# Normed projections, banded attention with meta tokens, gated mixing, output projection

A Trainium2 kernel in raw Bass, and a series of changes to it. Each change is traced through the code, then its result is given.

The kernel takes the sequence in two halves of 512 rows; each half transposes and normalises its frames, projects K, V and Q, then runs four groups of banded attention, pooling and gating into `mixed`. Weights and activations are split into a high and a low part, the scalar engine making the high part and the vector engine the remainder, so that the tensor engine adds three products per tile. The output projection then runs in two passes of seven block products each, which the vector engine combines from PSUM banks with residual rows loaded by DMA. Every engine has its own instruction queue, and explicit semaphore counts such as `s_blk`, `s_wh`, `s_qsd` and `s_p1` order their accesses to shared SBUF buffers and PSUM banks.

## The inputs

The reference program's inputs, by name, type and shape:

~~~text
x: float32 [1, 1024, 2048]
meta_tokens: float32 [16, 2048]
norm_g: float32 [1, 2048]
w_in: float32 [1, 2048, 4352]
pool_w: float32 [1, 4, 256, 256]
pool_scale: float32 [1, 1024]
q_norm_g: float32 [1, 64]
k_norm_g: float32 [1, 64]
sinks: float32 [1, 16]
w_out: float32 [1, 2048, 2048]
~~~

## The kernel

This version passes the check below. Parts that the changes do not touch are left out, as marked.

~~~python
from contextlib import ExitStack
import concourse.bass as bass
from concourse import mybir
P = 128
D = 2048
KT = D // P
META = 16
SEQ = 1024
HALF = 512
HALVES = SEQ // HALF
COLS = META + HALF
SUB = 272
ROW, META_AT = 576, 48
SPANS = ((slice(0, SUB), slice(SUB, COLS)), (slice(META, COLS),))
SPANS_BY = (0, 2, 3)
CHUNK = 64
NCH = HALF // CHUNK
HD = 64
PAIRS = 8
KVH = 2
GROUPS = 4
QUAD = 4
BAND = META + CHUNK
KEYS = BAND + CHUNK
EPS = 1e-6
MASKED = -1e30
ONE = 1
BLK = 512
TILE_BLKS = 4
RAW = 4
SPLIT = 4
LEAD = 3
KV_BLKS = 2 * TILE_BLKS
Q_BLKS = PAIRS * TILE_BLKS
G_BLKS = 6 * TILE_BLKS
IN_BLKS = KV_BLKS + Q_BLKS + GROUPS * G_BLKS
ROWT = HALF // P
UNITS = 4
FIRST_SPLITS = ({0: (0,), 3: (1, 2), 7: (3, 4), 11: (5, 6), 15: (7,)},
                {3: (3,), 7: (4,), 11: (5, 6), 15: (7,)})
FIRST_LOADS = ((0, 2), (2, 4), (4, 8), (8, 12), (12, 16))
Q4, P1, Q5, P2, Q6, Q7, Q3 = range(7)
HK = KT // 2
PASSES = 2
PASS = 7 * HK
OUT_AT = HALVES * IN_BLKS
OUT_BLKS = PASSES * PASS
T4, T5, T6, T7 = range(4)
A1_AT = (7, 8, 10, 12, 19, 21, 22, 24)
RES21, RES11, RES22, RES12 = 13, 17, 29, 45
C_ID, C_BLK, C_MASK = 0, 128, 256
C_INVW = C_MASK + KEYS
C_EPS = C_INVW + GROUPS
C_N = C_EPS + 1
V_SCALE, V_SINK, V_GQ, V_GK, V_G = 0, 8, 16, 17, 18
V_N = V_G + KT
PAD = 324
def hymba_layer(nc, xcat, norm_g, w_in, w_out, pool_w, vecs, consts, out):
    f32, f32r, bf16 = mybir.dt.float32, mybir.dt.float32r, mybir.dt.bfloat16
    ACT = mybir.ActivationFunctionType
    ALU = mybir.AluOpType
    AX = mybir.AxisListType
    ctx = ExitStack()
    with ctx:
        def sb(name, shape, dt=f32):
            return ctx.enter_context(nc.sbuf_tensor(name, shape, dt))
        def sem(name):
            return ctx.enter_context(nc.semaphore(name))
        mx0 = nc.dram_tensor("mx0", (KT, P, HALF), f32).ap()
        wsum = nc.dram_tensor("wsum", (4, PASSES, D // 2, BLK), f32).ap()
# ... lines 71 to 83 left out
        def sbi(name, shape, dt=f32):
            return inner.enter_context(nc.sbuf_tensor(name, shape, dt))
# ... lines 86 to 131 left out
        def x_tile(h, r, k):
            if h == 0:
                t = 4 * r + k // 4
            else:
                t = 2 * (k // 4) + r % 2 + HK * (r // 2)
            return mixed[:, t, k % 4 * P:(k % 4 + 1) * P]
        def x_rows(h, r):
            if h == 0:
                return mixed[:, 4 * r:4 * r + 4, :]
            t = r % 2 + HK * (r // 2)
            return mixed[:, t:t + 7:2, :]
        rb, gate_t, r_eps = row_buf[:, 0:COLS], row_buf[:, COLS:COLS + HALF], row_buf[:, COLS:2 * COLS]
        junk = row_buf[:, 0:D // 2].bitcast(bf16)
        def act_cols(k, c):
            at = slice(META_AT + c.start, META_AT + c.stop)
            return act_h[:, k, at], act_l[:, k, at]
# ... lines 148 to 168 left out
        R = [ctx.enter_context(nc.psum_tensor(f"R{i}", [P, BLK], f32)) for i in range(3)]
        S = ctx.enter_context(nc.psum_tensor("S", [P, 2, BLK], f32))
        PT = ctx.enter_context(nc.psum_tensor("PT", [P, BLK], f32))
        OP = ctx.enter_context(nc.psum_tensor("OP", [P, 2, BLK], f32))
        O, PM = OP[:, 0, :], OP[:, 1, :]
        KB, VB = ((R[0], R[1]), (PM,)), ((R[2], O), (R[0],))
        PVB = (((R[2], R[0]), (R[1], R[2])), ((R[2],), (R[1],)))
        OV = OP[:, :, :].rearrange("p b (c s n) -> p (b c) s n", c=2, s=2)
        QB = [S[:, 0, :]] + [(R[1][:, :], R[0][:, :], O)[t % 3] for t in range(PAIRS - 1)]
        FB = ([S[:, 0, :], S[:, 1, :], PT[:, :], PM[:, :]], [S[:, 0, :], S[:, 1, :], O])
        YB = ([R[0][:, :], S[:, 0, :], S[:, 1, :], O], [R[1][:, :], R[2][:, :], PT[:, :], PM])
# ... lines 180 to 295 left out
        ME = [ONE + 2 * GROUPS * (h + 1) for h in range(HALVES)]
        OE = [ONE + GROUPS * UNITS * (h + 1) for h in range(HALVES)]
        OUT_UNITS = HALVES * GROUPS * UNITS
        def left_tile(j, k):
            return {Q4: mixed[:, HK + k, :], P1: a1[:, k, :], Q5: s5[:, k, :], P2: a1[:, HK + k, :],
                    Q6: s6[:, k, :], Q7: mixed[:, k, :], Q3: s3[:, k, :]}[j]
        def product_done(eng, h, n):
            eng.wait_ge(s_blk, ONE + h * IN_BLKS + n + TILE_BLKS)
        def x_turn(h, k):
            return 1 + h * KT + k
        def span_banks(h, banks):
            return [(bank[:, 0:c.stop - c.start], c) for bank, c in zip(banks, SPANS[h])]
        def own_part(bank, c):
            lo = max(c.start, META)
            return bank[:, lo - c.start:], slice(lo - META, c.stop - META)
        @block.sync
        def _(sp):
            def load_block(n, slot, src, free=True):
                if free:
                    sp.wait_ge(s_wl, ONE + n - RAW + 1)
                sp.dma_start(raw[:, slot, :], src).then_inc(s_raw[slot], 16)
            def first_frames(i):
                k0, k1 = FIRST_LOADS[i]
                lo, hi = k0 % 4 * P, (k1 - 1) % 4 * P + P
                sp.dma_start(mixed[:, k0 // 4:KT:4, lo:hi],
                             xcat[META:META + HALF, k0 * P:k1 * P].rearrange("(r p) c -> p r c", p=P)).then_inc(s_xf[i], 16)
            def first_block(n, free=True):
                load_block(n, n % RAW, w_in[TILE_BLKS * (n % 2) + n // 2, :, :], free)
            def spill(q):
                sp.wait_ge(s_me, ONE + 2 * (q + 1))
                sp.wait_ge(s_oe, ONE + UNITS * (q + 1))
                for t in (2 * q, HK + 2 * q):
                    sp.dma_start(mx0[t:t + 2, :, :].rearrange("k p c -> p k c"), mixed[:, t:t + 2, :]).then_inc(s_sp, 16)
# ... lines 329 to 363 left out
                def group(g):
                    sp.wait_ge(s_pwl, ONE + h * GROUPS + g)
                    sp.dma_start(pw_raw.rearrange("p (a c) -> p a c", a=2),
                                 pool_w[g, :, :].rearrange("(a p) c -> p a c", p=P)).then_inc(s_pw, 16)
                    for b in range(G_BLKS):
                        n = KV_BLKS + Q_BLKS + g * G_BLKS + b
                        load_block(h0 + n, b % RAW, w_in[n, :, :])
                        if h == 0 and g and b == 6:
                            spill(g - 1)
                        if h == 0 and g and b == 14:
                            next_frames(g - 1)
# ... lines 375 to 380 left out
            def residual(dst, half, r, col, signal):
                sp.dma_start(dst[:, r, :], xcat[META + half * HALF + r * P:META + half * HALF + (r + 1) * P,
                                                col * BLK:(col + 1) * BLK]).then_inc(signal, 16)
# ... lines 384 to 428 left out
        def _(pool):
# ... lines 430 to 454 left out
            WSUMS = ((T5, "B11", False), (T5, "B12", True), (T6, T5, False), (T6, "B22", True),
# ... lines 456 to 502 left out
        def _(act):
            def copy(dst, src):
                return nc.scalar.activation(dst, src, ACT.Copy)
            def split_high(n4, off):
                slot = off % RAW
                act.wait_ge(s_raw[slot], 16 * (n4 + off // RAW + 1))
                if not (isinstance(n4, int) and n4 == 0 and off < SPLIT):
                    act.wait_ge(s_blk, ONE + n4 * RAW + (off - SPLIT + 1))
                copy(wh[:, slot, :], raw[:, slot, :]).then_inc(s_wh, 1)
            def first_stats(h, r):
                rows = x_rows(h, r)
                nc.scalar.activation(junk.rearrange("p (k c) -> p k c", c=BLK), rows, ACT.Square,
                                     accum_out=xss[:, r:r + 1]).then_inc(s_xsq, 1)
                act.wait_ge(s_xsq, h * ROWT + r + 1)
                root(P, r)
            def root(rows, col):
                nc.scalar.activation(xsd[0:rows, col:col + 1], xss[0:rows, col:col + 1], ACT.Sqrt,
                                     scale=1.0 / D, bias=eps[0:rows, :]).then_inc(s_xsd, 1)
            def x_high(h, k):
                act.wait_ge(s_xt, x_turn(h, k) + 1)
                if h:
                    act.wait_ge(s_blk, ONE + IN_BLKS - TILE_BLKS + k // 4 + 1)
                nc.scalar.activation(act_cols(k, slice(META, COLS))[0], FB[h][k % len(FB[h])], ACT.Copy,
                                     scale=vec[:, V_G + k:V_G + k + 1]).then_inc(s_xh, 1)
            eps = cst[:, C_EPS:C_EPS + 1]
            act.wait_ge(s_init, 1)
            nc.scalar.activation(junk[:, 0:1], kT[:, 0:1], ACT.Sqrt).then_inc(s_table, 1)
            act.wait_ge(s_table, 1)
            act.wait_ge(s_vec, 16)
            act.wait_ge(s_xg, 1)
            copy(act_cols(slice(0, KT), slice(0, META))[0], meta_g).then_inc(s_xh, 1)
            for h in range(HALVES):
                h4 = h * IN_BLKS // RAW
# ... lines 536 to 551 left out
                else:
                    copy(kT[:, 0:CHUNK], kT[:, HALF:HALF + CHUNK]).then_inc(s_kd, 1)
                    copy(vT[:, 0:CHUNK], vT[:, HALF:HALF + CHUNK]).then_inc(s_kd, 1)
                act.wait_ge(s_mix, ONE + h * GROUPS * 2)
                copy(ones_r, cst[:, C_BLK:C_BLK + P]).then_inc(s_ones, 1)
                for s in range(5, KV_BLKS):
                    split_high(h4, s + LEAD)
                    if s < 7:
                        first_stats(h, s - 3)
                if h == 0:
                    act.wait_ge(s_xm, 1)
                    root(META, ROWT)
                else:
                    act.wait_ge(s_me, ME[0])
                    act.wait_ge(s_oe, OE[0])
                def r_columns():
                    act.wait_ge(s_xrs, (2, 3)[h])
                    for r in range(ROWT):
                        copy(r_col[:, r, :], xrs[:, r:r + 1].to_broadcast([P, P])).then_inc(s_rc, 1)
                        nc.scalar.activation(e_col[:, r, :], xsd[:, r:r + 1].to_broadcast([P, P]), ACT.Square,
                                             scale=EPS ** 0.5).then_inc(s_rc, 1)
                    if h == 0:
                        copy(r_meta, xrs[0:META, ROWT:ROWT + 1].to_broadcast([META, P])).then_inc(s_rc, 1)
                        nc.scalar.activation(e_meta, xsd[0:META, ROWT:ROWT + 1].to_broadcast([META, P]), ACT.Square,
                                             scale=EPS ** 0.5).then_inc(s_rc, 1)
                def r_rows():
                    act.wait_ge(s_rt, h + 1)
# ... lines 579 to 584 left out
                def k_square():
                    act.wait_ge(s_blk, ONE + h * IN_BLKS + KV_BLKS - 1)
                    for bank, c in span_banks(h, KB[h]):
                        copy(k_own[:, c], bank).then_inc(s_ke, 1)
                    for bank, c in span_banks(h, KB[h]):
                        for dst in (k_sq, k_sqh):
                            nc.scalar.activation(dst[:, c], bank, ACT.Square).then_inc(s_ksq, 1)
                def k_sqrt():
                    c = slice(SPANS[h][0].start, COLS)
                    act.wait_ge(s_km, SPANS_BY[h + 1])
                    nc.scalar.activation(k_rs[:, c], k_rs[:, c], ACT.Sqrt).then_inc(s_ksd, len(SPANS[h]))
                r_columns()
                def v_all_out():
                    act.wait_ge(s_vt, h + 1)
                    copy(vm_all, R[2][0:META, 0:P]).then_inc(s_va, 1)
                    copy(v_all, S[:, :, :].rearrange("p b (c n) -> p (b c) n", c=4)).then_inc(s_va, 1)
                def k_band():
                    act.wait_ge(s_kn, h + 1)
                    for e in range(KVH):
                        src = slice(e * HD, (e + 1) * HD)
                        for band, dst in ((band_h, slice(0, HD)), (band_h, slice(HD, P))):
                            kb = band[dst, e, :].rearrange("p (c n) -> p c n", n=BAND)
                            copy(kb[:, :, 0:CHUNK],
                                 kT[src, :].rearrange("p (c n) -> p c n", n=CHUNK)).then_inc(s_kbh, 1)
                            copy(kb[:, :, CHUNK:BAND],
                                 k_meta[src, :].unsqueeze(1).to_broadcast([HD, NCH + 1, META])).then_inc(s_kbh, 1)
                def v_operand(e):
                    act.wait_ge(s_o, ONE + (h * KVH + e) * 2 * UNITS)
                    copy(v_s[:, :, 0, :], v_all[:, :, e * HD:(e + 1) * HD]).then_inc(s_vh, 1)
                    for at in (0, 32):
                        copy(vm[at:at + META, 0, :], vm_all[:, e * HD:(e + 1) * HD]).then_inc(s_vh, 1)
                def q_square(t):
                    product_done(act, h, KV_BLKS + t * TILE_BLKS)
                    if t >= 2:
                        act.wait_ge(s_qss, h * PAIRS + t - 1)
                    for dst in (q_sq[t % 2], q_sqh[t % 2]):
                        nc.scalar.activation(dst, QB[t], ACT.Square).then_inc(s_qsq, 1)
                def q_sqrt(t):
                    if t >= 2:
                        act.wait_ge(s_qn, h * PAIRS + t - 1)
                    act.wait_ge(s_qm, h * PAIRS + t + 1)
                    nc.scalar.activation(q_rs[t % 2], q_rs[t % 2], ACT.Sqrt).then_inc(s_qsd, 1)
                for s in range(Q_BLKS + 1):
                    if s and s % 4 == 0:
# ... lines 629 to 636 left out
                        k_sqrt()
                    if s > 4 and s % 4 == 1:
                        q_sqrt(s // 4 - 1)
                    if s == 10:
                        v_all_out()
                    if s == 18:
                        k_band()
                    if s == 23:
                        v_operand(0)
                q_sqrt(PAIRS - 1)
                act.wait_ge(s_qn, (h + 1) * PAIRS - 1)
                def mix_high(n):
                    p, s = divmod(n, PASS)
                    j, k = divmod(s, HK)
                    if n < 2:
                        act.wait_ge(s_s, ONE + OUT_UNITS)
                    elif n < 4:
                        act.wait_ge(s_o, ONE + OUT_UNITS)
                    else:
                        act.wait_ge(s_blk, ONE + OUT_AT + n - 3)
                    if p == 0:
                        if j == Q4:
                            act.wait_ge(s_oe, OE[1] - (UNITS if k < 6 else 0))
                        elif j in (P1, P2):
                            act.wait_ge(s_a1[k // 2], 16 * (1 + (j == P2)))
                        else:
                            act.wait_ge({Q5: s_s5, Q6: s_s6, Q7: s_s7, Q3: s_s3}[j], k + 1)
                    copy(mix_h[n % 4], left_tile(j, k)).then_inc(s_mh, 1)
                def group(g):
                    G = h * GROUPS + g
                    n0 = KV_BLKS + Q_BLKS + g * G_BLKS
                    n4 = h4 + (KV_BLKS + Q_BLKS) // RAW + g * (G_BLKS // RAW)
                    def qdiag(u):
                        act.wait_ge(s_s, ONE + G * UNITS + u)
                        q = mixed[:, bass.ds(PAIRS + g * 2 + u // 2, 1),
                                  (u % 2) * 256:(u % 2) * 256 + 256].rearrange(
                                      "p a (c t) -> p (a c) t", t=CHUNK)
                        copy(qs[0:HD, :, 0, :], q[0:HD]).then_inc(s_qdh, 1)
                        copy(qs[0:HD, :, 1, :], q[HD:P]).then_inc(s_qdh, 1)
                        copy(qs[HD:P, :, 1, :], q[HD:P]).then_inc(s_qdh, 1)
                    def exps(u):
                        act.wait_ge(s_nm, G * UNITS + u + 1)
                        sink = vec[:, bass.ds(V_SINK + g * 2 + u // 2, 1)]
                        for c in range(QUAD):
                            nc.scalar.activation(
                                prob[:, c, :], S[:, c // 2, (c % 2) * KEYS:(c % 2 + 1) * KEYS], ACT.Exp,
                                bias=nmax[:, c:c + 1], accum_out=den[:, c:c + 1]).then_inc(s_ex, 1)
                        nc.scalar.activation(esink[:, :], nmax[:, :], ACT.Exp, bias=sink).then_inc(s_ex, 1)
                    def p_high(u):
                        act.wait_ge(s_tp, ONE + G * UNITS + u + 1)
# ... lines 687 to 692 left out
                    def o_low(u):
                        act.wait_ge(s_o, ONE + G * UNITS + u + 1)
                        act.wait_ge(s_oe, ONE + G * UNITS + u)
                        copy(o_part[:, :].rearrange("p (c n) -> p c n", c=QUAD), OV[HD:P, :, 0, :]).then_inc(s_ol, 1)
                    def gate_tanh(n, bank):
                        act.wait_ge(s_gv[n], ONE + G + 1)
                        if n:
                            act.wait_ge(s_gt[n - 1], ONE + G + 1)
                        else:
                            act.wait_ge(s_gt[3], ONE + G)
                        nc.scalar.activation(gate_t, gate[n], ACT.Tanh, scale=0.5).then_inc(s_ge[n], 1)
                    def pv_out(jj):
                        product_done(act, h, n0 + 8 + 4 * jj)
                        act.wait_ge(s_dl, ONE + G * 2)
                        for bank, c in span_banks(h, PVB[h][jj]):
                            ins = copy(pv[jj][:, c], bank)
                        if h:
                            ins = copy(pv[jj][:, 0:META].unsqueeze(1), pv_last[:, bass.ds(g * 2 + jj, 1), :])
                        ins.then_inc(s_pve, 1)
                    def d_high(jj):
                        act.wait_ge(s_d, ONE + G * 2 + jj + 1)
                        act.wait_ge(s_mix, ONE + G * 2)
                        copy(d_h[:, jj, :], pv[jj][:, META:COLS]).then_inc(s_dh, 1)
                    def pw_high():
                        act.wait_ge(s_pw, 16 * (G + 1))
                        act.wait_ge(s_mix, ONE + G * 2)
                        copy(pw_h[:, :], pw_raw).then_inc(s_pwh, 1)
# ... lines 720 to 731 left out
                    todo[24].append((gate_tanh, 3, R[1]))
                    if isinstance(g, int) and g == 2:
                        todo[2].append((v_operand, 1))
                    if isinstance(g, int) and g == 3:
                        if h == 0:
                            todo[22].insert(0, (x_high, 1, 0))
                            todo[23].insert(0, (x_high, 1, 1))
                        else:
                            for n, s in enumerate((21, 22, 24)):
                                todo[s].insert(0, (mix_high, n))
                    for s in range(G_BLKS + 1):
                        if s == 12:
                            pv_out(0)
                        elif s == 16:
                            pv_out(1)
                        if s < G_BLKS:
                            split_high(n4, s + LEAD)
                        for f, *a in todo[s]:
                            f(*a)
                with act.Fori(0, 2) as g:
                    group(g)
                act.wait_ge(s_qn, (h + 1) * PAIRS)
                group(2)
                group(3)
            def first_product_out(p, r):
                act.wait_ge(s_blk, ONE + OUT_AT + p * PASS + 2 * HK)
                if p:
                    act.wait_ge(s_qp, ROWT * p)
                    act.wait_ge(s_q5, ROWT * p)
                    act.wait_ge(s_cp, ROWT * p)
                copy(p1[:, r, :], YB[(7 * p + P1) % 2][r]).then_inc(s_p1, 1)
            for n in range(OUT_BLKS):
                p, s = divmod(n, PASS)
                if n + LEAD < OUT_BLKS:
                    split_high(OUT_AT // RAW, n + LEAD)
                    mix_high(n + LEAD)
                if 2 * HK <= s < 2 * HK + ROWT:
                    first_product_out(p, s - 2 * HK)
        @block.vector
        def _(dve):
            def sub(dst, a, b):
                return nc.vector.tensor_tensor(dst, a, b, ALU.subtract)
            def split_low(n4, off):
                slot = off % RAW
                dve.wait_ge(s_wh, n4 * RAW + off + 1)
                sub(wl[:, slot, :], raw[:, slot, :], wh[:, slot, :]).then_inc(s_wl, 1)
            def x_low(h, k):
                dve.wait_ge(s_xh, x_turn(h, k) + 1)
                high, low = act_cols(k, slice(META, COLS))
                nc.vector.scalar_tensor_tensor(low, FB[h][k % len(FB[h])], vec[:, V_G + k:V_G + k + 1], high,
                                               ALU.mult, ALU.subtract).then_inc(s_xl, 1)
            dve.wait_ge(s_vec, 16)
            dve.wait_ge(s_xt, 1)
            nc.vector.tensor_tensor(meta_g, R[2][:, 0:KT * META].rearrange("p (k c) -> p k c", c=META),
                                    vec[:, V_G:V_G + KT].unsqueeze(2).to_broadcast([P, KT, META]),
                                    ALU.mult).then_inc(s_xg, 1)
            nc.vector.tensor_scalar(gq8[:, :], vec[:, V_GQ:V_GQ + 1], HD ** -0.5, None, ALU.mult).then_inc(s_gq, 1)
            nc.vector.tensor_scalar(hscale[:, :], vec[:, V_SCALE:V_SCALE + PAIRS], 0.5, None, ALU.mult).then_inc(s_gq, 1)
            dve.wait_ge(s_xh, 1)
            meta_h, meta_l = act_cols(slice(0, KT), slice(0, META))
            sub(meta_l, meta_g, meta_h).then_inc(s_xl, 1)
            for h in range(HALVES):
                h4 = h * IN_BLKS // RAW
# ... lines 795 to 798 left out
                        split_low(h4, off)
                if h == 0:
                    nc.vector.tensor_tensor(meta_sq, x_meta, x_meta, ALU.mult).then_inc(s_xmm, 1)
                    dve.wait_ge(s_xmm, 1)
                    nc.vector.tensor_reduce(xss[0:META, ROWT:ROWT + 1], meta_sq, AX.X, ALU.add).then_inc(s_xm, 1)
                    dve.wait_ge(s_gq, 2)
                    dve.wait_ge(s_init, 5)
                for s in range(5, KV_BLKS):
                    split_low(h4, s + LEAD)
                dve.wait_ge(s_xsd, (ROWT + 1, 2 * ROWT + 1)[h])
                nc.vector.reciprocal(xrs[:, 0:ROWT], xsd[:, 0:ROWT]).then_inc(s_xrs, 1)
                if h == 0:
                    nc.vector.reciprocal(xrs[0:META, ROWT:ROWT + 1], xsd[0:META, ROWT:ROWT + 1]).then_inc(s_xrs, 1)
                def k_square_low():
                    for n, c in enumerate(SPANS[h]):
                        dve.wait_ge(s_ksq, 2 * (SPANS_BY[h] + n + 1))
                        sub(k_sql[:, c], k_sq[:, c], k_sqh[:, c]).then_inc(s_ksl, 1)
                def k_mean():
                    dve.wait_ge(s_rb, (4, 6)[h])
                    dve.wait_ge(s_kss, h + 1)
                    for bank, c in span_banks(h, (PT, PM)):
                        nc.vector.scalar_tensor_tensor(k_rs[:, c], bank, 1.0 / HD, r_eps[:, c],
                                                       ALU.mult, ALU.add).then_inc(s_km, 1)
                def v_out():
                    if h:
# ... lines 824 to 835 left out
                    nc.vector.reciprocal(k_rs[:, c], k_rs[:, c]).then_inc(s_krs, 1)
                    dve.wait_ge(s_krs, h + 1)
                    if h == 0:
                        nc.vector.scalar_tensor_tensor(k_meta[:, :], k_own[:, 0:META], gk,
                                                       k_rs[:, 0:META], ALU.mult, ALU.mult)
                    else:
                        dve.wait_ge(s_kd, 1)
                    nc.vector.scalar_tensor_tensor(kT[:, CHUNK:CHUNK + HALF], k_own[:, META:COLS], gk,
                                                   k_rs[:, META:COLS], ALU.mult, ALU.mult).then_inc(s_kn, 1)
                def k_band():
                    for e in range(KVH):
                        src = slice(e * HD, (e + 1) * HD)
                        high = band_h[src, e, :].rearrange("p (c n) -> p c n", n=BAND)
                        dve.wait_ge(s_kbh, 8 * h + (2, 8)[e])
                        for dst in (slice(0, HD), slice(HD, P)):
                            low = band_x[dst, e, :].rearrange("p (c n) -> p c n", n=BAND)
                            sub(low[:, :, 0:CHUNK], kT[src, :].rearrange("p (c n) -> p c n", n=CHUNK),
                                high[:, :, 0:CHUNK])
                            ins = sub(low[:, :, CHUNK:BAND],
                                      k_meta[src, :].unsqueeze(1).to_broadcast([HD, NCH + 1, META]),
                                      high[:, :, CHUNK:BAND])
                    ins.then_inc(s_kbl, 1)
                def v_operand(e):
                    dve.wait_ge(s_vh, 3 * (h * KVH + e + 1))
                    sub(v_s[:, :, 1, :], v_all[:, :, e * HD:(e + 1) * HD], v_s[:, :, 0, :])
                    sub(vm[64:64 + META, 0, :], vm_all[:, e * HD:(e + 1) * HD], vm[0:META, 0, :]).then_inc(s_vl, 1)
                def square_low(t):
                    dve.wait_ge(s_qsq, 2 * (h * PAIRS + t + 1))
                    sub(q_sql[t % 2], q_sq[t % 2], q_sqh[t % 2]).then_inc(s_qsl, 1)
                def q_mean(t):
                    dve.wait_ge(s_qss, h * PAIRS + t + 1)
                    nc.vector.scalar_tensor_tensor(q_rs[t % 2], (PT, PM)[t % 2][:, :], 1.0 / HD, r_eps[:, META:COLS],
                                                   ALU.mult, ALU.add).then_inc(s_qm, 1)
                def q_norm(t):
                    n = h * PAIRS + t
                    dve.wait_ge(s_qsd, n + 1)
                    nc.vector.reciprocal(q_rs[t % 2], q_rs[t % 2]).then_inc(s_qrs, 1)
                    dve.wait_ge(s_qrs, n + 1)
                    nc.vector.scalar_tensor_tensor(mixed[:, PAIRS + t, :], QB[t], gq8[:, :],
                                                   q_rs[t % 2], ALU.mult, ALU.mult).then_inc(s_qn, 1)
                for s in range(Q_BLKS + 1):
# ... lines 877 to 882 left out
                    if s == 3:
                        k_mean()
                        v_out()
                    if s == 4:
                        k_norm()
                    if s > 4 and s % 4 == 1:
                        q_mean(s // 4 - 1)
                    if s > 4 and s % 4 == 2:
                        q_norm(s // 4 - 1)
                    if s == 21:
                        k_band()
                    if s == 25:
                        v_operand(0)
                q_mean(PAIRS - 1)
                q_norm(PAIRS - 1)
                def mix_low(n):
                    p, s = divmod(n, PASS)
                    j, k = divmod(s, HK)
                    dve.wait_ge(s_mh, n + 1)
                    sub(mix_l[n % 4], left_tile(j, k), mix_h[n % 4]).then_inc(s_ml, 1)
                def mix_out(g, jj, bank):
                    G = h * GROUPS + g
                    dve.wait_ge(s_mix, ONE + G * 2 + jj + 1)
                    dve.wait_ge(s_gt[2 + jj], ONE + G + 1)
# ... lines 907 to 910 left out
                def group(g):
                    G = h * GROUPS + g
                    n0 = KV_BLKS + Q_BLKS + g * G_BLKS
                    n4 = h4 + (KV_BLKS + Q_BLKS) // RAW + g * (G_BLKS // RAW)
                    def qdiag(u):
# ... lines 916 to 919 left out
                        sub(qs[HD:P, :, 0, :], q[0:HD], qs[0:HD, :, 0, :])
                        sub(qs[HD:P, :, 1, :], q[HD:P], qs[HD:P, :, 1, :]).then_inc(s_qdl, 1)
                    def row_max(u):
                        dve.wait_ge(s_s, ONE + G * UNITS + u + 1)
# ... lines 924 to 972 left out
                    def gate_in(n, bank):
                        product_done(dve, h, n0 + (0, 4, 16, 20)[n])
                        nc.vector.tensor_tensor(gate[n], bank[:, :], rb[:, META:COLS], ALU.mult).then_inc(s_gv[n], 1)
                    def gate_out(n):
                        dve.wait_ge(s_ge[n], G + 1)
                        nc.vector.scalar_tensor_tensor(gate[n], gate_t, 1.0, gate[n],
                                                       ALU.add, ALU.mult).then_inc(s_gt[n], 1)
                    def pooled(jj):
                        dve.wait_ge(s_sum, G * 2 + jj + 1)
                        nc.vector.scalar_tensor_tensor(
                            pv[jj][:, META:COLS], psum_w[0][:, META:COLS],
                            cst[:, bass.ds(C_INVW + g, 1)], pv[jj][:, META:COLS],
                            ALU.mult, ALU.subtract).then_inc(s_d, 1)
                    def d_low(jj):
                        dve.wait_ge(s_dh, G * 2 + jj + 1)
                        sub(d_l[:, jj, :], pv[jj][:, META:COLS], d_h[:, jj, :]).then_inc(s_dl, 1)
                    def pw_low():
                        dve.wait_ge(s_pwh, G + 1)
                        sub(pw_l[:, :], pw_raw, pw_h[:, :]).then_inc(s_pwl, 1)
                    todo = {s: [] for s in range(G_BLKS + 1)}
                    for u in range(UNITS):
# ... lines 994 to 1010 left out
                    todo[24].append((gate_out, 3))
                    if isinstance(g, int) and g == 2:
                        todo[4].append((v_operand, 1))
                    if isinstance(g, int) and g == 3:
                        if h == 0:
                            todo[23].insert(0, (x_low, 1, 0))
                            todo[24].insert(0, (x_low, 1, 1))
                        else:
                            for n, s in enumerate((21, 22, 24)):
                                todo[s].insert(0, (mix_low, n))
                    if h == 0 or not (isinstance(g, int) and g == 3):
                        todo[24] += [(mix_out, g, 0, PT), (mix_out, g, 1, R[2])]
                    for s in range(G_BLKS + 1):
                        if s < G_BLKS:
                            split_low(n4, s + LEAD)
                        for f, *a in todo[s]:
                            f(*a)
                with dve.Fori(0, 2) as g:
                    group(g)
                group(2)
                group(3)
            def add(dst, a, b):
                return nc.vector.tensor_tensor(dst, a, b, ALU.add)
            def sum5(k):
                if k == 0:
                    dve.wait_ge(s_blk, ONE + OUT_AT)
                    dve.wait_ge(s_me, ME[1])
                    dve.wait_ge(s_oe, OE[1])
                sub(s5[:, k, :], mixed[:, k, :], mixed[:, HK + k, :]).then_inc(s_s5, 1)
            def sum6(k):
                dve.wait_ge(s_a1[k // 2], 16)
                dve.wait_ge(s_s5, k + 1)
                sub(s6[:, k, :], a1[:, k, :], s5[:, k, :]).then_inc(s_s6, 1)
            def sum7(k):
                dve.wait_ge(s_a1[k // 2], 16)
                dve.wait_ge(s_s5, k + 1)
                sub(mixed[:, k, :], mixed[:, k, :], a1[:, k, :]).then_inc(s_s7, 1)
            def sum3(k):
                dve.wait_ge(s_a1[k // 2], 32)
                dve.wait_ge(s_s6, k + 1)
                sub(s3[:, k, :], a1[:, HK + k, :], s6[:, k, :]).then_inc(s_s3, 1)
            def bank(p, j, r):
                return YB[(7 * p + j) % 2][r]
            def product_out(p, j):
                dve.wait_ge(s_blk, ONE + OUT_AT + p * PASS + (j + 1) * HK)
            def q4_out(p, r):
                product_out(p, Q4)
                dve.wait_ge(s_r21, 16 * ROWT * (p + 1))
                add(c21[:, r, :], bank(p, Q4, r), c21[:, r, :]).then_inc(s_q4, 1)
            def q4_p1(p, r):
                dve.wait_ge(s_q4, p * ROWT + r + 1)
                dve.wait_ge(s_p1, p * ROWT + r + 1)
                add(c21[:, r, :], c21[:, r, :], p1[:, r, :]).then_inc(s_qp, 1)
            def q5_out(p, r):
                product_out(p, Q5)
                dve.wait_ge(s_p1, p * ROWT + r + 1)
                if p:
                    dve.wait_ge(s_v22, p * ROWT)
                    dve.wait_ge(s_v12, p * ROWT)
                sub(v12[:, r, :], bank(p, Q5, r), p1[:, r, :]).then_inc(s_q5, 1)
            def c11_p1(p, r):
                dve.wait_ge(s_p1, p * ROWT + r + 1)
                dve.wait_ge(s_r1, 16 * ROWT * (2 * p + 1))
                add(c1[:, r, :], c1[:, r, :], p1[:, r, :]).then_inc(s_cp, 1)
            def c11_out(p, r):
                product_out(p, P2)
                dve.wait_ge(s_cp, p * ROWT + r + 1)
                add(c1[:, r, :], bank(p, P2, r), c1[:, r, :]).then_inc(s_c11, 1)
            def q6_out(p, r):
                product_out(p, Q6)
                dve.wait_ge(s_q5, p * ROWT + r + 1)
                add(v12[:, r, :], bank(p, Q6, r), v12[:, r, :]).then_inc(s_v, 1)
                dve.wait_ge(s_qp, p * ROWT + r + 1)
                sub(c21[:, r, :], c21[:, r, :], bank(p, Q6, r)).then_inc(s_z, 1)
            def v_add(p, r):
                dve.wait_ge(s_v, p * ROWT + r + 1)
                dve.wait_ge(s_r22, 16 * ROWT * (p + 1))
                add(c22[:, r, :], c22[:, r, :], v12[:, r, :]).then_inc(s_v22, 1)
                dve.wait_ge(s_r1, 16 * ROWT * (2 * p + 2))
                add(c1[:, r, :], c1[:, r, :], v12[:, r, :]).then_inc(s_v12, 1)
            def q7_out(p, r):
                product_out(p, Q7)
                dve.wait_ge(s_v22, p * ROWT + r + 1)
                add(c22[:, r, :], bank(p, Q7, r), c22[:, r, :]).then_inc(s_c22, 1)
                dve.wait_ge(s_z, p * ROWT + r + 1)
                sub(c21[:, r, :], c21[:, r, :], bank(p, Q7, r)).then_inc(s_c21, 1)
            def q3_out(p, r):
                if p == PASSES - 1 and r < ROWT - 1:
                    dve.wait_ge(s_y, r + 1)
                else:
                    product_out(p, Q3)
                dve.wait_ge(s_v12, p * ROWT + r + 1)
                add(c1[:, r, :], bank(p, Q3, r), c1[:, r, :]).then_inc(s_c12, 1)
            todo = {n: [] for n in range(OUT_BLKS)}
            for i in range(ROWT):
# ... lines 1106 to 1131 left out
        def _(pe):
# ... lines 1133 to 1158 left out
            last.then_inc(s_xt, 1)
            def first_group(h, k):
                if h == 0:
                    for i, (k0, k1) in enumerate(FIRST_LOADS):
                        if k == k0:
                            pe.wait_ge(s_xf[i], 16)
                else:
                    if k % 4 == 0:
                        pe.wait_ge(s_xc, 32 * (k // 4 + 1))
                    if k == 0:
                        pe.wait_ge(s_ex, ONE + GROUPS * UNITS * (QUAD + 1))
                    elif k == 2:
                        pe.wait_ge(s_oe, OE[0])
                    elif k > 2:
                        pe.wait_ge(s_xl, x_turn(h, k - 3) + 1)
                for r in range(ROWT):
                    last = nc.tensor.transpose(FB[h][k % len(FB[h])][:, r * P:(r + 1) * P], x_tile(h, r, k), ident)
                last.then_inc(s_xt, 1)
            for k in range(4):
                first_group(0, k)
            def first_tiles(h):
                for n in range(KV_BLKS):
                    b, banks = n // 2, (KB, VB)[n % 2][h]
                    pe.wait_ge(s_wl, ONE + h * IN_BLKS + n + 1)
                    if h == 0 and n == 1:
                        pe.wait_ge(s_xg, 1)
                    ahead = len(FB[h])
                    for kk in range(4):
                        k = 4 * b + kk
                        w = slice(kk * P, (kk + 1) * P)
                        if n % 2 == 0:
                            pe.wait_ge(s_xl, x_turn(h, k) + 1)
                        for bank, c in zip(banks, SPANS[h]):
                            o = bank[:, 0:c.stop - c.start]
                            xh, xl = act_cols(k, c)
                            mm(o, wh[:, n % SPLIT, w], xh, start=(k == 0), stop=False)
                            mm(o, wh[:, n % SPLIT, w], xl, start=False, stop=False)
                        for bank, c in zip(banks, SPANS[h]):
                            o = bank[:, 0:c.stop - c.start]
                            xh, xl = act_cols(k, c)
                            last = mm(o, wl[:, n % SPLIT, w], xh, start=False, stop=(k == KT - 1))
                        if kk == 3:
                            last.then_inc(s_blk, 1)
                        if n % 2 == 0 and k + ahead < KT:
                            first_group(h, k + ahead)
            for h in range(HALVES):
                if h:
                    first_group(1, 2)
                    pe.wait_ge(s_gv[2], ONE + GROUPS)
                first_tiles(h)
                if h:
                    pe.wait_ge(s_gv[3], ONE + GROUPS)
                    pe.wait_ge(s_me, ME[0])
                def gate_bank_read(n, count):
                    pe.wait_ge(s_gv[n], ONE + count)
# ... lines 1214 to 1265 left out
                def group(g, e, late):
                    G = h * GROUPS + g
# ... lines 1268 to 1308 left out
                    def next_frames(k):
                        first_group(1, k)
# ... lines 1311 to 1320 left out
                    def events(s):
                        for f, u in when.get(s, ()):
                            f(u)
# ... lines 1324 to 1360 left out
            for n in range(OUT_BLKS):
# ... lines 1362 to 1373 left out
                for r in range(ROWT):
                    if k == 0:
                        if j == Q4 and p == 0 and r == ROWT - 1:
                            pe.wait_ge(s_oe, OE[1])
                        elif j == Q4 and p:
                            pe.wait_ge(s_c21, (p - 1) * ROWT + r + 1)
                        elif j == P1 and p:
                            pe.wait_ge(s_c12, (p - 1) * ROWT + r + 1)
                        elif j == Q5:
                            pe.wait_ge(s_q4, p * ROWT + r + 1)
                        elif j == P2:
                            pe.wait_ge(s_p1, p * ROWT + r + 1)
                        elif j == Q6:
                            pe.wait_ge(s_q5, p * ROWT + r + 1)
                        elif j == Q7:
                            pe.wait_ge(s_c11, p * ROWT + r + 1)
                        elif j == Q3:
                            pe.wait_ge(s_z, p * ROWT + r + 1)
                    c = slice(r * P, (r + 1) * P)
                    mh, ml = mix_h[slot][:, c], mix_l[slot][:, c]
                    mm(banks[r], mh, wh[:, slot, :], start=(k == 0), stop=False)
                    mm(banks[r], mh, wl[:, slot, :], start=False, stop=False)
# ... lines 1396 to 1417 left out
def kernel(x, meta_tokens, norm_g, w_in, pool_w, pool_scale, q_norm_g, k_norm_g, sinks, w_out):
# ... lines 1419 to 1422 left out
    vecs = np.concatenate([
        a(pool_scale)[0].reshape(PAIRS, P).T,
        np.repeat(a(sinks)[0].reshape(PAIRS, 2).T, HD, axis=0),
        np.tile(a(q_norm_g)[0], 2)[:, None],
        np.tile(a(k_norm_g)[0], 2)[:, None],
# ... lines 1428 to 1439 left out
    args = [nc.dram_tensor(n, v.shape, mybir.dt.from_np(v.dtype), kind="ExternalInput").ap()
            for n, v in arrays.items()]
    out = nc.dram_tensor("out", (SEQ, D), mybir.dt.float32, kind="ExternalOutput").ap()
# ... lines 1443 to 1446 left out
~~~

## The check

Each version is built for the chip and then run in the instruction-level simulator with its race detector on. The run must end, and the outputs must be finite and agree with the reference within bounds. A version can fail by a data race (a PSUM bank conflict among them), a semaphore race, a deadlock, NaN or inf, wrong values, a read of memory that it has not written, or a refusal by the build. The simulator fills memory that was never written with NaN and refuses most reads of bytes that still belong to an earlier tile.

## Change 1, to the kernel above

~~~diff
--- before.py
+++ after.py
@@ -54,7 +54,7 @@
 C_N = C_EPS + 1
 V_SCALE, V_SINK, V_GQ, V_GK, V_G = 0, 8, 16, 17, 18
 V_N = V_G + KT
-PAD = 324
+PAD = 196
 def hymba_layer(nc, xcat, norm_g, w_in, w_out, pool_w, vecs, consts, out):
     f32, f32r, bf16 = mybir.dt.float32, mybir.dt.float32r, mybir.dt.bfloat16
     ACT = mybir.ActivationFunctionType
@@ -805,7 +805,7 @@
                     dve.wait_ge(s_init, 5)
                 for s in range(5, KV_BLKS):
                     split_low(h4, s + LEAD)
-                dve.wait_ge(s_xsd, (ROWT + 1, 2 * ROWT + 1)[h])
+                dve.wait_ge(s_xsd, (2, 3)[h])
                 nc.vector.reciprocal(xrs[:, 0:ROWT], xsd[:, 0:ROWT]).then_inc(s_xrs, 1)
                 if h == 0:
                     nc.vector.reciprocal(xrs[0:META, ROWT:ROWT + 1], xsd[0:META, ROWT:ROWT + 1]).then_inc(s_xrs, 1)
@@ -842,19 +842,19 @@
                         dve.wait_ge(s_kd, 1)
                     nc.vector.scalar_tensor_tensor(kT[:, CHUNK:CHUNK + HALF], k_own[:, META:COLS], gk,
                                                    k_rs[:, META:COLS], ALU.mult, ALU.mult).then_inc(s_kn, 1)
-                def k_band():
-                    for e in range(KVH):
-                        src = slice(e * HD, (e + 1) * HD)
-                        high = band_h[src, e, :].rearrange("p (c n) -> p c n", n=BAND)
-                        dve.wait_ge(s_kbh, 8 * h + (2, 8)[e])
-                        for dst in (slice(0, HD), slice(HD, P)):
-                            low = band_x[dst, e, :].rearrange("p (c n) -> p c n", n=BAND)
-                            sub(low[:, :, 0:CHUNK], kT[src, :].rearrange("p (c n) -> p c n", n=CHUNK),
-                                high[:, :, 0:CHUNK])
-                            ins = sub(low[:, :, CHUNK:BAND],
-                                      k_meta[src, :].unsqueeze(1).to_broadcast([HD, NCH + 1, META]),
-                                      high[:, :, CHUNK:BAND])
-                    ins.then_inc(s_kbl, 1)
+                def k_band(e):
+                    src = slice(e * HD, (e + 1) * HD)
+                    high = band_h[src, e, :].rearrange("p (c n) -> p c n", n=BAND)
+                    dve.wait_ge(s_kbh, 8 * h + (2, 8)[e])
+                    for dst in (slice(0, HD), slice(HD, P)):
+                        low = band_x[dst, e, :].rearrange("p (c n) -> p c n", n=BAND)
+                        sub(low[:, :, 0:CHUNK], kT[src, :].rearrange("p (c n) -> p c n", n=CHUNK),
+                            high[:, :, 0:CHUNK])
+                        ins = sub(low[:, :, CHUNK:BAND],
+                                  k_meta[src, :].unsqueeze(1).to_broadcast([HD, NCH + 1, META]),
+                                  high[:, :, CHUNK:BAND])
+                    if e == 1:
+                        ins.then_inc(s_kbl, 1)
                 def v_operand(e):
                     dve.wait_ge(s_vh, 3 * (h * KVH + e + 1))
                     sub(v_s[:, :, 1, :], v_all[:, :, e * HD:(e + 1) * HD], v_s[:, :, 0, :])
@@ -889,12 +889,10 @@
                         q_mean(s // 4 - 1)
                     if s > 4 and s % 4 == 2:
                         q_norm(s // 4 - 1)
-                    if s == 21:
-                        k_band()
+                    if s in (19, 23):
+                        k_band((s - 19) // 4)
                     if s == 25:
                         v_operand(0)
-                q_mean(PAIRS - 1)
-                q_norm(PAIRS - 1)
                 def mix_low(n):
                     p, s = divmod(n, PASS)
                     j, k = divmod(s, HK)
~~~

The change lowers `PAD`, sets the vector engine's `s_xsd` thresholds to 2 and 3, splits `k_band` into two steps, and removes the `q_mean` and `q_norm` calls after the Q loop. Two things are to be checked: whether the `s_xsd` thresholds match the increments that `root` makes before `xsd` is read, and whether `s_qm` and `s_qn` still reach every count waited for.

`root` raises `s_xsd` once per call. Half 0 makes four calls through `first_stats` and a fifth in `root(META, ROWT)`, which stands after the loop's last `split_high` and first waits for `s_xm`. A threshold of 2 is met by two of the `first_stats` roots. Columns 0 to 3 have other cover: the last `split_low` waited for `s_wh` at 11, raised by a copy that the scalar engine issues after `first_stats(h, 3)`. Column 4 has none, because `root(META, ROWT)` is issued behind that copy. The second `nc.vector.reciprocal` reads `xsd[0:META, ROWT:ROWT + 1]` with nothing ordering it after the write, which is a data race. In half 1 the count of 3 is already passed by half 0's five.

The Q loop ends at `s` = 32, so its `q_mean` and `q_norm` calls stop at `t` = 6. `s_qm` stays at 7 while `q_sqrt(PAIRS - 1)` waits for 8, a second fault that would deadlock. The reciprocal stands ahead of the Q loop on the vector queue, so the race is met first.

Verdict: it fails with a data race.

Result: the version failed with a data race.

~~~text
RaceCondition: Single-core race (core 0)
READ(xsd) without proper synchronization with prior op WRITE(xsd) which is Activation instruction #39, but this READ is only synchronized with Activation instructions through #38.
Prior Instruction I-1349 : ACT Activation wait:S[s_xm]>=1 out=[dt.float32@xsd_set+4:[[5, 16], [1, 1]]] in=[dt.float32@xss_set+4:[[5, 16], [1, 1]], dt.float32@cst_set+404:[[405, 16], [1, 1]], 0.00048828125, 0] func=ActivationFunctionType.Sqrt  update:S[s_xsd]++1
Current Instruction I-4093 : DVE Reciprocal out=[dt.float32@xrs_set+4:[[5, 16], [1, 1]]] in=[dt.float32@xsd_set+4:[[5, 16], [1, 1]]]  update:S[s_xrs]++1
~~~

## Change 2, to the kernel above

This one passes the check and is taken as given; some later changes start from it.

~~~diff
--- before.py
+++ after.py
@@ -54,7 +54,7 @@
 C_N = C_EPS + 1
 V_SCALE, V_SINK, V_GQ, V_GK, V_G = 0, 8, 16, 17, 18
 V_N = V_G + KT
-PAD = 324
+PAD = 196
 def hymba_layer(nc, xcat, norm_g, w_in, w_out, pool_w, vecs, consts, out):
     f32, f32r, bf16 = mybir.dt.float32, mybir.dt.float32r, mybir.dt.bfloat16
     ACT = mybir.ActivationFunctionType
@@ -758,7 +758,6 @@
                 if p:
                     act.wait_ge(s_qp, ROWT * p)
                     act.wait_ge(s_q5, ROWT * p)
-                    act.wait_ge(s_cp, ROWT * p)
                 copy(p1[:, r, :], YB[(7 * p + P1) % 2][r]).then_inc(s_p1, 1)
             for n in range(OUT_BLKS):
                 p, s = divmod(n, PASS)
~~~

## Change 3, on top of change 2

~~~diff
--- before.py
+++ after.py
@@ -744,12 +744,14 @@
                             pv_out(0)
                         elif s == 16:
                             pv_out(1)
+                        if s == 1 and isinstance(g, int) and g == 0:
+                            q_sqrt(PAIRS - 1)
                         if s < G_BLKS:
                             split_high(n4, s + LEAD)
                         for f, *a in todo[s]:
                             f(*a)
-                with act.Fori(0, 2) as g:
-                    group(g)
+                group(0)
+                group(1)
                 act.wait_ge(s_qn, (h + 1) * PAIRS)
                 group(2)
                 group(3)
@@ -758,6 +760,7 @@
                 if p:
                     act.wait_ge(s_qp, ROWT * p)
                     act.wait_ge(s_q5, ROWT * p)
+                    act.wait_ge(s_cp, ROWT * p)
                 copy(p1[:, r, :], YB[(7 * p + P1) % 2][r]).then_inc(s_p1, 1)
             for n in range(OUT_BLKS):
                 p, s = divmod(n, PASS)
~~~

The change unrolls the scalar engine's first two groups, calls `q_sqrt(PAIRS - 1)` in step 1 of group 0, and restores the `s_cp` wait in `first_product_out`. Two things are to be checked: whether the unrolled `group(0)` and `group(1)` issue the waits and increments of the loop they replace, and whether `q_rs` for the last tile gets one square root and `s_qsd` one increment per half.

In `group(0)` of half 0, `n4` is 0 + 40 // 4 + 0 = 10, so `split_high`, which skips its `s_blk` wait only for an integer `n4` of 0, still waits. `G` and `n0` take the values the loop gave them. The other printed `isinstance(g, int)` guards of `group` ask for 2 or 3. Both groups keep their waits and increments, and group 0 gains one call.

The Q loop issues `q_sqrt` for `t` = 0 to 6, and `q_sqrt(PAIRS - 1)` still follows it. The call in step 1 is a second in-place root of `q_rs[1]`. Its waits, `s_qn` at 6 and `s_qm` at 8, were met for the first call, and the `s_qn` wait between the two, for 7, counts earlier tiles. The first root reports on `s_qsd`, which none of these names. The second root reads `q_rs[1]` with nothing ordering it after the first write: a data race.

Even in order, the value could be a fourth root, and `s_qsd` would stand at 9 after half 0, which lets `q_norm(0)` of half 1 pass early.

Verdict: it fails with a data race.

Result: the version failed with a data race.

~~~text
RaceCondition: Single-core race (core 0)
READ(scr) without proper synchronization with prior op WRITE(scr) which is Activation instruction #129, but this READ is only synchronized with Activation instructions through #128.
Prior Instruction I-1538 : ACT Activation wait:S[s_qm]>=8 out=[dt.float32@scr_set+2592:[[7168, 128], [1, 512]]] in=[dt.float32@scr_set+2592:[[7168, 128], [1, 512]], 0, 1, 0] func=ActivationFunctionType.Sqrt  update:S[s_qsd]++1
Current Instruction I-1545 : ACT Activation wait:S[s_qm]>=8 out=[dt.float32@scr_set+2592:[[7168, 128], [1, 512]]] in=[dt.float32@scr_set+2592:[[7168, 128], [1, 512]], 0, 1, 0] func=ActivationFunctionType.Sqrt  update:S[s_qsd]++1
~~~

## Change 4, to the kernel above

~~~diff
--- before.py
+++ after.py
@@ -1017,10 +1017,12 @@
                             todo[24].insert(0, (x_low, 1, 1))
                         else:
                             for n, s in enumerate((21, 22, 24)):
-                                todo[s].insert(0, (mix_low, n))
+                                todo[s].append((mix_low, n))
                     if h == 0 or not (isinstance(g, int) and g == 3):
                         todo[24] += [(mix_out, g, 0, PT), (mix_out, g, 1, R[2])]
                     for s in range(G_BLKS + 1):
+                        if s == 1 and isinstance(g, int) and g == 0:
+                            q_mean(PAIRS - 1)
                         if s < G_BLKS:
                             split_low(n4, s + LEAD)
                         for f, *a in todo[s]:
~~~

The change appends `mix_low` to its steps instead of inserting it first, and adds to `group` a guarded `q_mean(PAIRS - 1)` at step 1 for an integer `g` of 0. Two things are to be checked: whether `q_mean(PAIRS - 1)` is issued exactly once per half, given how `group` is called, and whether nothing now ahead of `mix_low` in steps 21, 22 and 24 depends on `s_ml`.

The vector engine's `group` is called under `with dve.Fori(0, 2) as g:` and then as `group(2)` and `group(3)`. The loop's `g` is a run-time value, which is why the code already tests `isinstance(g, int) and g == 2`. The only integers that arrive are 2 and 3. The new guard is false each time `group` is built and emits nothing, so the `q_mean(PAIRS - 1)` after the Q loop is the one call for `t` = 7, and `s_qm` gains 8 per half.

`mix_low` is listed for `h` = 1, `g` = 3, with `n` = 0, 1, 2 still in order. `mix_l` is read in the tensor engine's `for n in range(OUT_BLKS)` loop, which follows its loop over halves, so group 3's matmuls are issued before anything `s_ml` releases. `gate_out(3)` in step 24 awaits `s_ge[3]` from `gate_tanh`; the `mix_high` calls ahead of that wait for `s_s`, `s_o` and `s_oe`. The tiles read, `mixed` 8 to 10, belong to groups 0 and 1, while group 3 owns 14 and 15. The move only delays `mix_low`.

Verdict: it passes the check.

Result: the version passed the check.

## Change 5, on top of change 2

This one passes the check and is taken as given; a later change starts from it.

~~~diff
--- before.py
+++ after.py
@@ -758,6 +758,7 @@
                 if p:
                     act.wait_ge(s_qp, ROWT * p)
                     act.wait_ge(s_q5, ROWT * p)
+                    act.wait_ge(s_cp, ROWT * p)
                 copy(p1[:, r, :], YB[(7 * p + P1) % 2][r]).then_inc(s_p1, 1)
             for n in range(OUT_BLKS):
                 p, s = divmod(n, PASS)
~~~

## Change 6, to the kernel above

~~~diff
--- before.py
+++ after.py
@@ -1025,8 +1025,10 @@
                             split_low(n4, s + LEAD)
                         for f, *a in todo[s]:
                             f(*a)
-                with dve.Fori(0, 2) as g:
-                    group(g)
+                        if s == 1 and isinstance(g, int) and g == 0:
+                            q_norm(PAIRS - 1)
+                group(0)
+                group(1)
                 group(2)
                 group(3)
             def add(dst, a, b):
@@ -1174,7 +1176,7 @@
                 for r in range(ROWT):
                     last = nc.tensor.transpose(FB[h][k % len(FB[h])][:, r * P:(r + 1) * P], x_tile(h, r, k), ident)
                 last.then_inc(s_xt, 1)
-            for k in range(4):
+            for k in range(2):
                 first_group(0, k)
             def first_tiles(h):
                 for n in range(KV_BLKS):
@@ -1199,7 +1201,10 @@
                             last = mm(o, wl[:, n % SPLIT, w], xh, start=False, stop=(k == KT - 1))
                         if kk == 3:
                             last.then_inc(s_blk, 1)
-                        if n % 2 == 0 and k + ahead < KT:
+                        if h == 0 and k < 2 and n % 2 == 0:
+                            first_group(h, 2 * k + 2)
+                            first_group(h, 2 * k + 3)
+                        elif n % 2 == 0 and k + ahead < KT:
                             first_group(h, k + ahead)
             for h in range(HALVES):
                 if h:
~~~

The change unrolls the vector engine's first two groups, adds `q_norm(PAIRS - 1)` in step 1 of group 0, and issues two `first_group` calls before `first_tiles` and two after each of its first two steps. Two things are to be checked: whether each `FB` bank is read before a later `first_group` overwrites it, and whether the last tile is normalised once per half, with one `s_qn` increment.

The tensor queue issues `first_group` 0 and 1 before `first_tiles(0)`, 2 and 3 after step 0, 4 and 5 after step 1, and `k + 4` after each step `k` from 2 to 11: all 16 once, in order. `FB[0]` has four banks, so 4 overwrites the bank of 0 and 5 that of 1. Both follow step 1's wait for `s_xl` at `x_turn(0, 1) + 1` = 3, the meta columns plus `x_low(0, 0)` and `x_low(0, 1)`, each behind its own `x_high`. Each bank is read before reuse.

`q_norm(PAIRS - 1)` still stands after the Q loop, and step 1 of `group(0)` issues it again. In half 0 the first call raises `s_qrs` to 8. The second issues a new reciprocal on `q_rs[1]`, then waits for `s_qrs` at 8, already met. Its `scalar_tensor_tensor` reads `q_rs[1]` without waiting for that reciprocal. The Trainium skill's VectorE page states that the drain between vector instructions does not make such a read safe. This is a data race; the tile's `q_rs` is also inverted twice, and `s_qn` gains nine per half.

Verdict: it fails with a data race.

Result: the version failed with a data race.

~~~text
RaceCondition: Single-core race (core 0)
READ(scr) without proper synchronization with prior op WRITE(scr) which is DVE instruction #124, but this READ is only synchronized with DVE instructions through #118.
Prior Instruction I-4259 : DVE Reciprocal wait:S[s_qsd]>=8 out=[dt.float32@scr_set+2592:[[7168, 128], [1, 512]]] in=[dt.float32@scr_set+2592:[[7168, 128], [1, 512]]]  update:S[s_qrs]++1
[cut]
~~~

## Change 7, on top of change 5

~~~diff
--- before.py
+++ after.py
@@ -558,9 +558,13 @@
                     split_high(h4, s + LEAD)
                     if s < 7:
                         first_stats(h, s - 3)
+                act.wait_ge(s_xsq, (h + 1) * ROWT)
+                nc.scalar.activation(xsd[:, 0:ROWT], xss[:, 0:ROWT], ACT.Sqrt,
+                                     scale=1.0 / D, bias=eps).then_inc(s_xsd, 1)
                 if h == 0:
                     act.wait_ge(s_xm, 1)
-                    root(META, ROWT)
+                    nc.scalar.activation(xsd[0:META, ROWT:ROWT + 1], xss[0:META, ROWT:ROWT + 1], ACT.Sqrt,
+                                         scale=1.0 / D, bias=eps[0:META, :]).then_inc(s_xsd, 1)
                 else:
                     act.wait_ge(s_me, ME[0])
                     act.wait_ge(s_oe, OE[0])
@@ -643,7 +647,6 @@
                         k_band()
                     if s == 23:
                         v_operand(0)
-                q_sqrt(PAIRS - 1)
                 act.wait_ge(s_qn, (h + 1) * PAIRS - 1)
                 def mix_high(n):
                     p, s = divmod(n, PASS)
@@ -738,7 +741,7 @@
                             todo[23].insert(0, (x_high, 1, 1))
                         else:
                             for n, s in enumerate((21, 22, 24)):
-                                todo[s].insert(0, (mix_high, n))
+                                todo[s].append((mix_high, n))
                     for s in range(G_BLKS + 1):
                         if s == 12:
                             pv_out(0)
~~~

The change adds one square root over all `ROWT` columns of `xsd`, writes out the meta root, removes `q_sqrt(PAIRS - 1)` after the Q loop, and appends `mix_high` to its steps. Two things are to be checked: whether `s_xsd` at the vector engine's thresholds implies that every `xsd` column to be read is final, and whether `s_qsd` reaches the count that `q_norm(PAIRS - 1)` awaits.

`first_stats` has already called `root(P, r)` for columns 0 to 3, and the added activation writes `xsd[:, 0:ROWT]`, the same four. It waits for `s_xsq` at 4, a count raised by the `ACT.Square` instructions. `root(P, 3)` is issued after the fourth Square and reports only on `s_xsd`. The new write of column 3 is therefore not ordered after `root(P, 3)`: a data race within the scalar engine. Both store the same root of the same `xss`, so either order of the two writes leaves the same value; the race detector refuses the unordered writes all the same.

The count is a fault of its own. `s_xsd` now reaches 5 with the added activation, before the meta root makes it 6, so the vector engine's `ROWT + 1` = 5 no longer covers `xsd[0:META, ROWT:ROWT + 1]`.

The Q loop's last root is `q_sqrt(6)`, so with the call after it gone `s_qsd` stops at 7 in half 0 while `q_norm(PAIRS - 1)` waits for 8. The vector queue would stop there. Both faults lie behind the second write of `xsd`, which is met first.

Verdict: it fails with a data race.

Result: the version failed with a data race.

~~~text
RaceCondition: Single-core race (core 0)
WRITE(xsd) without proper synchronization with prior op WRITE(xsd) which is Activation instruction #37, but this WRITE is only synchronized with Activation instructions through #36.
Prior Instruction I-1344 : ACT Activation wait:S[s_xsq]>=4 out=[dt.float32@xsd_set+3:[[5, 128], [1, 1]]] in=[dt.float32@xss_set+3:[[5, 128], [1, 1]], dt.float32@cst_set+404:[[405, 128], [1, 1]], 0.00048828125, 0] func=ActivationFunctionType.Sqrt  update:S[s_xsd]++1
Current Instruction I-1349 : ACT Activation wait:S[s_xsq]>=4 out=[dt.float32@xsd_set:[[5, 128], [1, 4]]] in=[dt.float32@xss_set:[[5, 128], [1, 4]], dt.float32@cst_set+404:[[405, 128], [1, 1]], 0.00048828125, 0] func=ActivationFunctionType.Sqrt  update:S[s_xsd]++1
~~~
